# Pooling and differential-attention mixing, then a routed top-two expert layer

A Trainium2 kernel in raw Bass, and a series of changes to it. Each change is traced through the code, then its result is given.

SP streams weight blocks through four-slot rings; ACT copies each mixing block, and three quarters of each expert block, to an F32R high part, the DVE subtracts to get the low part, and PE multiplies both into the eight-bank PSUM tensor `bank`. As the last mixing tiles finish the DVE adds the residual into `h`, PE transposes `h` by way of `bank`, ACT copies it to `hT`, and PE forms router logits that the DVE turns into two expert choices and weights per token. Each pass over expert pairs gathers tokens with one-hot matmuls on `sel`, runs gate, up and down products, and scatters the rows to `y_tok` through Pool before a last normalisation. SBUF tensors sit at fixed offsets given to `at` and share bytes over time. Counted semaphores order the engines, and `Chain` makes the DVE wait for its own earlier steps.

## The inputs

The reference program's inputs, by name, type and shape:

~~~text
x: float32 [1, 256, 2048]
rel_bias_table: float32 [32, 8]
norm_mix_gain: float32 [1, 2048]
w_in: float32 [1, 2048, 4096]
w_merge_gate: float32 [1, 2048, 4096]
b_merge_gate: float32 [1, 4096]
pool_mix: float32 [1, 4, 256, 256]
pool_scale: float32 [1, 1024]
w_up_pool: float32 [1, 1024, 2048]
lambda_q1: float32 [1, 64]
lambda_k1: float32 [1, 64]
lambda_q2: float32 [1, 64]
lambda_k2: float32 [1, 64]
subln_gain: float32 [1, 128]
w_up_attn: float32 [1, 1024, 2048]
w_out: float32 [1, 2048, 2048]
norm_ffn_gain: float32 [1, 2048]
w_router_group: float32 [1, 2048, 4]
b_router_group: float32 [1, 4]
w_router_expert: float32 [1, 4, 2048, 8]
b_router_expert: float32 [1, 4, 8]
w_expert_gate: float32 [1, 32, 2048, 512]
w_expert_up: float32 [1, 32, 2048, 512]
w_expert_down: float32 [1, 32, 512, 2048]
final_norm_gain: float32 [2048]
~~~

## The kernel

This version passes the check below. Parts that the changes do not touch are left out, as marked.

~~~python
from contextlib import ExitStack
import concourse.bass as bass
from concourse import mybir
F32 = mybir.dt.float32
F32R = mybir.dt.float32r
I32 = mybir.dt.int32
U32 = mybir.dt.uint32
ALU = mybir.AluOpType
ACT = mybir.ActivationFunctionType
AX = mybir.AxisListType.X
P = 128
TOK = 256
TT = TOK // P
D = 2048
KT = D // P
BLK = 1024
BANK = 512
RING = 4
UNIT = 4096
POOL_W = 1024
WINDOWS = (2, 4, 8, 16)
HEADS = 8
DH = 64
NEG = -1e30
EPS = 1e-6
LAMBDA_INIT = 0.2
N_GROUPS = 4
N_EXP = 32
F_EXP = 512
CAP = 64
PAIRS = N_EXP // 2
PASSES = TOK // CAP
PAIR_UNITS = 12
HALF = 2 * BLK
MIX_UNITS = 96
AHEAD = 4
NG = 3
NQ = 4
FILLS = KT // 2
BIG = 1000.0
class Chain:
    def __init__(self, eng, sem):
        self.eng, self.sem, self.base, self.k, self.outer = eng, sem, 0, 0, []
    def step(self, ins):
        ins.then_inc(self.sem, 1)
        self.k += 1
    def settle(self):
        self.eng.wait_ge(self.sem, self.base + self.k)
    def enter(self, i, steps):
        self.outer.append((self.base, self.k, steps))
        self.base, self.k = self.base + self.k + i * steps, 0
    def leave(self, count):
        base, k, steps = self.outer.pop()
        assert self.k == steps, (self.k, steps)
        self.base, self.k = base, k + count * steps
def pair_units():
    return ([(k, e, h) for e in range(2) for k in ("gate", "up") for h in range(2)]
            + [("down", e, h) for e in range(2) for h in range(2)])
def build(nc, t):
    with ExitStack() as ctx:
        def sem(name):
            return ctx.enter_context(nc.semaphore(name))
        ctx.enter_context(nc.sbuf_tensor("fence", [P, 207 * 256], F32))
        first = 16512
        def at(name, kib, shape, dtype=F32):
            size = 4
            for n in shape[1:]:
                size *= n
            assert kib * 1024 + size <= 207 * 1024
            return nc.alloc_sbuf_tensor_at(name, shape, dtype, offset=first + int(kib * 1024))
# ... lines 71 to 100 left out
        o_sq = at("o_sq", 199, [P, TT, P])
        mixT_hi = at("mixT_hi", 64, [P, 8, TOK], F32R)
        mixT_lo = at("mixT_lo", 72, [P, 8, TOK], F32R)
        oT_hi = at("oT_hi", 144, [P, 8, TOK], F32R)
        oT_lo = at("oT_lo", 152, [P, 8, TOK], F32R)
        merged = at("merged", 80, [P, TT, D])
        x_again = at("x_again", 96, [P, TT, D])
        mergT_hi = at("mergT_hi", 64, [P, KT, TOK], F32R)
        mergT_lo = at("mergT_lo", 112, [P, KT, TOK], F32R)
        h = at("h", 144, [P, TT, D])
        ident = at("ident", 200, [P, P])
        iota = at("iota", 200.5, [P, P])
        w_rout = at("w_rout", 201, [P, KT, 36])
        small = at("small", 203.5, [P, 224])
        tri = at("tri", 204.5, [P, P])
        ones = at("ones", 205, [P, P])
        gain_ffn = at("gain_ffn", 188, [P, D])
        hg = at("hg", 80, [P, TT, D])
        hT = at("hT", 166, [P, KT, TOK])
        sq2_junk = at("sq2_junk", 196, [P, BLK])
        rt = at("rt", 160, [P, TT, 8, 36])
        hn_hi = at("hn_hi", 112, [P, TT, KT, P], F32R)
        hn_lo = at("hn_lo", 128, [P, TT, KT, P], F32R)
        xg = at("xg", 64, [P, 2 * KT, 2, CAP], F32R)
        w_hi = at("w_hi", 80, [P, NQ, 1024], F32R)
        w_lo = at("w_lo", 96, [P, NQ, 1024], F32R)
        sel = at("sel", 163, [P, TT, P], F32R)
        sel12 = at("sel12", 164, [P, TT, 2, P])
        part = at("part", 166, [CAP, BANK])
        g_sb = at("g_sb", 168, [CAP, BANK])
        u_sb = at("u_sb", 170, [CAP, BANK])
        silu_g = at("silu_g", 172, [CAP, BANK])
        hid = at("hid", 174, [CAP, BANK])
        y_part = at("y_part", 176, [CAP, 2 * BANK])
        hidT = at("hidT", 180, [P, 2, 4, P], F32R)
        y_sb = at("y_sb", 188, [P, D])
        slot_row = at("slot_row", 196, [P, 1], U32)
# ... lines 138 to 167 left out
        bank = ctx.enter_context(nc.psum_tensor("bank", [P, 8, BANK], F32))
# ... lines 169 to 211 left out
        def unit_count(s, u):
            return (s * (PAIR_UNITS // RING) + (u // RING + 1)) * 16
# ... lines 214 to 222 left out
        def _(sp):
            for tt in range(TT):
                sp.dma_start(x_in[:, tt, :], t["x"][tt * P:(tt + 1) * P, :]).then_inc(x_ld[tt], 16)
            def rows2(w, j, c0):
                return w[j * 2 * P:(j + 1) * 2 * P, bass.ds(c0, BLK)].rearrange("(t p) n -> p t n", p=P)
            def m_load(slot, src):
                sp.dma_start(mring[:, slot, :].rearrange("p (k n) -> p k n", n=BLK), src).then_inc(m_landed[slot], 16)
            for j in range(8):
                if j >= RING:
# ... lines 232 to 242 left out
            for w, nblk, nj in (("w_up_pool", 2, 4), ("w_up_attn", 2, 4), ("w_out", 2, 8)):
                for b in range(nblk):
                    for j in range(nj):
                        sp.wait_ge(m_lo_ok, 2 * (m - RING) + 2)
                        m_load(m % RING, rows2(t[w], j, b * BLK))
                        m += 1
            def load(slot, src, cols):
                sp.dma_start(ring[:, slot, :].rearrange("p (k n) -> p k n", n=cols), src).then_inc(landed[slot], 16)
            sp.wait_ge(m_used, 2 * MIX_UNITS)
            sp.sem_inc(unit_free, RING)
            def pair(step, q):
                for u, (kind, e, half) in enumerate(units):
                    sp.wait_ge(unit_free, step * PAIR_UNITS + (u + 1))
                    expert = bass.ds(q * 2 + e, 1)
                    if kind == "down":
                        src = t["w_e_down"][expert, :, half * BLK:(half + 1) * BLK].rearrange(
                            "e (k p) n -> p (e k) n", p=P)
                        load(u % RING, src, BLK)
                    else:
                        src = t["w_e_" + kind][expert].rearrange("e (p k) n -> p (e k) n", p=P)
                        load(u % RING, src[:, half * 8:(half + 1) * 8, :], F_EXP)
# ... lines 264 to 300 left out
            def pair(s, q):
                pool.wait_ge(y_free, s * 4 + 4)
                pool.sem_inc(held, 1)
                pool.indirect_dma_start(t["y_tok"], bass.IndirectOffsetOnAxis(ap=slot_row[:], axis=0), y_sb[:], None,
                                        bounds_check=2 * TOK - 1, oob_is_err=False).then_inc(y_st, 16)
                pool.wait_ge(y_st, s * 16 + 16)
                pool.sem_inc(ysb_free, 1)
# ... lines 308 to 312 left out
        def _(pe):
# ... lines 314 to 317 left out
            def transposes(src, f, out_bank, done):
                for i in range(2):
                    for tt in range(TT):
                        c = (2 * f + i) * P
                        last = nc.tensor.transpose(bank[:, out_bank, i * TOK + tt * P:i * TOK + (tt + 1) * P],
                                                   src[:, tt, c:c + P], ident[:])
                last.then_inc(done, 1)
# ... lines 325 to 328 left out
            for f in range(8):
                transposes(x_in, f, f, xT_ps)
            def tile(base, i, hi, lo, k, head, tail, bank0, wait_bank=None):
                b = i % AHEAD
                pe.wait_ge(m_lo_ok, base + (i + 1))
                for c in range(2):
                    cols = slice(c * BANK, (c + 1) * BANK)
                    for tt in range(TT):
                        if wait_bank:
                            wait_bank(2 * c + tt)
                        toks, out = slice(tt * P, (tt + 1) * P), bank[:, bank0 + 2 * c + tt, :]
                        mm(out, hi[:, k, toks], m_hi[:, b, cols], start=head, stop=False)
                        mm(out, lo[:, k, toks], m_hi[:, b, cols], start=False, stop=False)
                        last = mm(out, hi[:, k, toks], m_lo[:, b, cols], start=False, stop=tail)
                last.then_inc(m_used, 1)
# ... lines 344 to 356 left out
            for i in range(4):
                mm(bank[:, i, :], flip[:], hankel[:, 2 * i:2 * i + 2, :], start=True, stop=True).then_inc(flip_ps, 1)
            pe.wait_ge(pool_ld, 32)
            pe.wait_ge(emptied_a, 12)
# ... lines 361 to 397 left out
            def head_values(n, head):
# ... lines 399 to 401 left out
                mm(bank[:, 4, P:2 * P], amapT[:, P:2 * P], v[0], start=True, stop=False)
                mm(bank[:, 4, P:2 * P], amapT[:, 2 * P:3 * P], v[1], start=False, stop=True).then_inc(o_ps, 1)
            def head_out_transpose(n):
                pe.wait_ge(on_ok, n)
                for tt in range(TT):
                    last = nc.tensor.transpose(bank[:, 7, tt * P:(tt + 1) * P], o_n[:, tt, :], ident[:])
                last.then_inc(oT_ps, 1)
            with pe.Fori(0, 4) as b:
                for k in range(KT):
# ... lines 411 to 422 left out
                    tile(b * 16 + 64, k, xT_hi, xT_lo, k, k == 0, k == KT - 1, 0,
                         (lambda i: pe.wait_ge(low_free, b * 4 + (i + 1))) if k == 0 else None)
                head_out_transpose(b * 2 + 2)
            base = 8 * KT
            pe.wait_ge(low_free, 20)
            pe.wait_ge(mix_lo_ok, 1)
            for b in range(4):
# ... lines 430 to 434 left out
                for k in range(8):
# ... lines 436 to 440 left out
                            transposes(merged, f, f, mT_ps)
                    tile(base, 8 * b + k, hi, lo, k, k == 0, k == 7, 4 * (b % 2),
                         (lambda i: pe.wait_ge(up_free, 4 * (b - 2) + i + 1)) if b >= 2 and k == 0 else None)
            pe.wait_ge(mT_lo_ok, 4)
            for b in range(2):
                for k in range(KT):
                    if b == 0 and k == 4:
                        pe.wait_ge(merged_ok, 2)
                        for f in range(4, 8):
                            transposes(merged, f, f, mT_ps)
                    if b == 0 and k == 8:
                        pe.wait_ge(mT_lo_ok, 8)
                    if b == 1 and k == 8:
                        pe.wait_ge(h_ok, 4)
                        for f in range(4):
                            transposes(h, f, f, hT_ps)
                    tile(base, 32 + 16 * b + k, mergT_hi, mergT_lo, k, k == 0, k == KT - 1, 4 * b)
            pe.wait_ge(hT_ok, 4)
            pe.wait_ge(rout_ld, 80)
            for k in range(KT):
                if k == 5:
                    pe.wait_ge(h_ok, 8)
                    for f in range(4, 8):
                        transposes(h, f, f, hT_ps)
                if k >= 8 and k % 2 == 0:
                    pe.wait_ge(hT_ok, k // 2 + 1)
                for tt in range(TT):
                    last = mm(bank[:, 2 + tt, 0:36], hT[:, k, tt * P:(tt + 1) * P], w_rout[:, k, :],
                              start=k == 0, stop=k == KT - 1)
            last.then_inc(logit_ps, 1)
            pe.wait_ge(mask_ok, 1)
            mask = rt[:, :, 6, 0:32]
            mm(bank[:, 5, 0:32], tri[:], mask[:, 0, :], start=True, stop=True)
            mm(bank[:, 5, 32:64], ones[:], mask[:, 0, :], start=True, stop=False)
            mm(bank[:, 5, 32:64], tri[:], mask[:, 1, :], start=False, stop=True)
            mm(bank[:, 5, 64:96], ones[:], mask[:, 0, :], start=True, stop=False)
            mm(bank[:, 5, 64:96], ones[:], mask[:, 1, :], start=False, stop=True).then_inc(rank_ps, 1)
            def gather_part(f, part_i, out_bank):
                for i in range(2):
                    c = part_i * 256 + i * P
                    for tt in range(TT):
                        last = mm(bank[:, out_bank, c:c + P], (hn_hi, hn_lo)[part_i][:, tt, 2 * f + i, :],
                                  sel[:, tt, :], start=tt == 0, stop=tt == TT - 1)
                return last
            def gather_fill(f):
                gather_part(f, 0, 7)
                gather_part(f, 1, 7).then_inc(gath_ps, 1)
            pe.wait_ge(rowno_ld, 16)
            pe.wait_ge(hi_ok, TT)
            pe.wait_ge(sel_ok, 1)
            for f in range(FILLS):
                gather_part(f, 0, f)
            pe.wait_ge(lo_ok, TT)
            for f in range(FILLS):
                gather_part(f, 1, f).then_inc(gath_ps, 1)
            pe.sem_inc(split_free, NQ)
            def pair(s, _):
                for u, (kind, e, half) in enumerate(units):
                    slot = u % RING
                    if u == 0:
                        pe.wait_ge(gath_a, s * 4 + 4)
                        pe.wait_ge(gath_d, s * 4 + 4)
                    if u == 8:
                        pe.wait_ge(hidT_lo, s * 2 + 1)
                        pe.wait_ge(sel_ok, s + 2)
                    if u == 10:
                        pe.wait_ge(hidT_lo, s * 2 + 2)
                    if u >= 10:
                        pe.wait_ge(y_free, s * 4 + (u - 9))
                    if u >= 8:
                        f = 2 * (u - 8)
                        pe.wait_ge(gath_d, s * 4 + (4 + f // 2))
                        gather_fill(f)
                    pe.wait_ge(landed[slot], unit_count(s, u))
                    def tile(i, moving_hi, moving_lo):
                        if kind == "down":
                            k, c = i // 2, i % 2
                            stat_op, out = hidT[:, e, k, :], bank[:, 2 + 2 * half + c, :]
                            head, tail = k == 0, k == 3
                        else:
                            k = 8 * half + i
                            stat_op, out = xg[:, 2 * k + e, :, :], bank[:, 0 if kind == "gate" else 1, :]
                            head, tail = k == 0, k == KT - 1
                        if moving_hi is None:
                            return mm(out, stat_op.bitcast(F32), ring[:, slot, i * BANK:(i + 1) * BANK],
                                      start=head, stop=tail)
                        mm(out, stat_op, moving_hi, start=head, stop=False)
                        return mm(out, stat_op, moving_lo, start=False, stop=tail)
                    for g in range(NG):
                        n = s * (PAIR_UNITS * NG) + (u * NG + g + 1)
                        b = (u * NG + g) % NQ
                        pe.wait_ge(w_lo_ok, n)
                        for i in range(2):
                            last = tile(2 * g + i, w_hi[:, b, i * BANK:(i + 1) * BANK], w_lo[:, b, i * BANK:(i + 1) * BANK])
                        last.then_inc(split_free, 1)
                    if u >= 8:
                        f = 2 * (u - 8) + 1
                        pe.wait_ge(gath_a, s * 4 + (4 + (f + 1) // 2))
                        gather_fill(f)
                    for i in range(2 * NG, 8):
                        if i == 7 and u in (4, 8):
                            pe.wait_ge(hid_ok, s * 2 + (u // 4))
                        last = tile(i, None, None)
                    last.then_inc(unit_free, 1)
                    if u == 2:
                        for tt in range(TT):
                            for j in range(2):
                                last = mm(bank[:, 6, 0:1], sel12[:, tt, j, :], row_of[:, tt, j:j + 1],
                                          start=tt + j == 0, stop=tt + j == TT)
                        last.then_inc(slot_ps, 1)
                    if u in (4, 8):
                        for k in range(4):
                            last = nc.tensor.transpose(bank[:, 6, k * CAP:(k + 1) * CAP], hid[:, k * P:(k + 1) * P],
                                                       ident[0:CAP, 0:CAP])
                        last.then_inc(hidT_ps, 1)
# ... lines 556 to 559 left out
        def _(act):
# ... lines 561 to 566 left out
            act.dma_start(subln, t["subln"]).then_inc(sm_ld, 16)
            act.dma_start(gain_fT, t["gain_fT"]).then_inc(sm_ld, 16)
            act.dma_start(lam_in[:], t["lam"].partition_broadcast(P)).then_inc(lam_ld, 16)
            act.dma_start(flip[:], t["c_flip"]).then_inc(flip_ld, 16)
            act.sem_inc(emptied_a, 4)
            act.sem_inc(bank7_free, 1)
            for tt in range(TT):
                act.wait_ge(x_ld[tt], 16)
                f(sq_junk[:, tt, :], x_in[:, tt, :], ACT.Square, accum_out=stat[:, tt:tt + 1]).then_inc(ssq1, 1)
            act.wait_ge(var1, 1)
            f(stat[:, 4:6], stat[:, 2:4], ACT.Sqrt).then_inc(std1, 1)
            act.wait_ge(inv1, 1)
            f(x_in[:, 0, :], x_in[:, 0, :], ACT.Copy, scale=stat[:, 6:7]).then_inc(xs_ok, 1)
            act.wait_ge(sm_ld, 64)
            def split(base, i, first=False):
# ... lines 582 to 585 left out
                f(m_hi[:, i % AHEAD, :], mring[:, (i // 2) % RING, (i % 2) * BLK:(i % 2 + 1) * BLK],
                  ACT.Copy).then_inc(m_hi_ok, 1)
            for b in range(8):
                act.wait_ge(xT_ps, b + 1)
# ... lines 590 to 599 left out
            with act.Fori(0, 2) as b:
                for i in range(AHEAD, 2 * KT + AHEAD):
                    split(b * 32, i)
                    if i % KT == AHEAD - 1:
                        half = i // KT - 1
                        act.wait_ge(m_used, b * 32 + KT * (half + 1))
                        for tt in range(TT):
                            f(proj[:, tt, bass.ds(b * (2 * BLK) + half * BLK, BANK)], bank[:, 4 * half + tt, :],
                              ACT.Copy).then_inc(emptied_a, 1)
            for b in range(4):
                act.wait_ge(pooled_ps, b + 1)
                f(pooledT[:, 2 * b:2 * b + 2, :].rearrange("p k n -> p (k n)"), bank[:, 4 + b, :],
                  ACT.Copy).then_inc(pooledT_ok, 1)
            act.wait_ge(emptied_d, 12)
            act.wait_ge(emptied_a, 12)
            def stage(n, head):
                for a, scale in ((0, float(DH) ** -0.5), (1, 1.0)):
                    last = f(qk[:, a, :, :], proj[:, :, bass.ds(head * P + (1 + a) * BLK, P)], ACT.Copy, scale=scale)
                last.then_inc(staged, 1)
            with act.Fori(0, 4) as b:
                stage(b * 2 + 1, b * 2)
                for i in range(AHEAD, KT + AHEAD):
# ... lines 622 to 624 left out
                    if point == 0:
                        act.wait_ge(qkT_ps, n)
                        f(qkT[:].rearrange("p a n -> p (a n)"), bank[:, 4, :], ACT.Copy).then_inc(qkT_ok, 1)
                    if point == 2:
                        act.wait_ge(nmax_ok, n)
# ... lines 630 to 635 left out
                    if point == 4:
                        act.wait_ge(aT_ps, n)
                        f(amapT[:], bank[:, 7, 0:3 * P], ACT.Copy).then_inc(aT_ok, 1)
                    if point == 5:
                        act.wait_ge(o_ps, n)
# ... lines 641 to 648 left out
                    if point == 7:
                        act.wait_ge(oT_ps, n)
                        f(oT[:, bass.ds(head, 1), :].rearrange("p a n -> p (a n)"), bank[:, 7, 0:TOK], ACT.Copy,
                          scale=gain_o).then_inc(bank7_free, 1)
                act.wait_ge(low_free, b * 4 + 8)
                cols = bass.ds(b * BLK, BLK)
                f(gates[:, :, cols], gates[:, :, cols], ACT.Sigmoid).then_inc(sig_ok, 1)
            act.wait_ge(m_used, 8 * KT)
            for i in range(2):
                f(mixT_hi[:, 4 * i:4 * i + 4, :], mixedT[:, 4 * i:4 * i + 4, :], ACT.Copy).then_inc(mix_hi_ok, 1)
            def high_transposed(f0):
                for g in range(f0, f0 + 4):
                    act.wait_ge(mT_ps, g + 1)
                    f(mergT_hi[:, 2 * g:2 * g + 2, :].rearrange("p k n -> p (k n)"), bank[:, g, :],
                      ACT.Copy).then_inc(mT_hi_ok, 1)
            def h_transposed(f0):
                for g in range(f0, f0 + 4):
                    act.wait_ge(hT_ps, g + 1)
                    for i in range(2):
                        k = 2 * g + i
                        last = f(hT[:, k, :], bank[:, g, i * TOK:(i + 1) * TOK], ACT.Copy, scale=gain_fT[:, k:k + 1])
                    last.then_inc(hT_ok, 1)
            def squares(b):
                for tt in range(TT):
                    j = 2 * b + tt
                    act.wait_ge(h_ok, 4 * b + 2 * tt + 2)
                    if j:
                        act.wait_ge(ssq2, j)
                    f(sq2_junk[:], h[:, tt, b * BLK:(b + 1) * BLK], ACT.Square,
                      accum_out=ssq_h[:, j:j + 1]).then_inc(ssq2, 1)
            for i in range(AHEAD, 64):
                split(8 * KT, i)
                if i == 9:
                    act.wait_ge(bank7_free, HEADS + 1)
                    f(oT_hi[:], oT[:], ACT.Copy).then_inc(oT_hi_ok, 1)
                if i == 28 + AHEAD - 1:
                    high_transposed(0)
                if i == 36 + AHEAD - 1:
                    high_transposed(4)
# ... lines 688 to 693 left out
            act.wait_ge(var2, 1)
            f(stat[:, 12:14], stat[:, 10:12], ACT.Sqrt).then_inc(std2, 1)
            act.wait_ge(inv2, 1)
            act.wait_ge(hg_ok, 2 * TT)
            for tt in range(TT):
                f(hn_hi[:, tt, :, :], hg[:, tt, :].rearrange("p (q k) -> p k q", k=KT), ACT.Copy,
                  scale=stat[:, 14 + tt:15 + tt]).then_inc(hi_ok, 1)
            act.wait_ge(gdiff, 1)
            f(rt[:, :, 1, 0:4], rt[:, :, 1, 0:4], ACT.Exp).then_inc(gexp, 1)
            act.wait_ge(mdiff, 1)
            f(stat[:, 20:22], stat[:, 18:20], ACT.Exp).then_inc(mexp, 1)
            def gather_out(f_i, n, b=7):
                act.wait_ge(gath_ps, n)
                src = bank[:, b, :].rearrange("p (a c s) -> p a c s", a=2, s=CAP)
                f(xg[:, 4 * f_i:4 * f_i + 4, :, :].rearrange("p c a s -> p a c s"), src, ACT.Copy).then_inc(gath_a, 1)
            for f_i in range(0, FILLS, 2):
                gather_out(f_i, f_i + 1, f_i)
            def pair(s, q):
                def after(u):
                    kind, e, half = units[u]
                    n = s * 2 + (e + 1)
                    done = s * PAIR_UNITS + (RING + u + 1)
                    if kind == "gate" and half == 1:
                        act.wait_ge(unit_free, done)
                        f(part[:], bank[CAP:P, 0, :], ACT.Copy).then_inc(g_part, 1)
                    if kind == "up" and half == 1:
                        act.wait_ge(g_sum, n)
                        f(silu_g[:], g_sb[:], ACT.Silu)
                        act.wait_ge(unit_free, done)
                        f(part[:], bank[CAP:P, 1, :], ACT.Copy).then_inc(u_part, 1)
                    if u in (4, 8):
                        act.wait_ge(hidT_ps, s * 2 + (u // 4))
                        f(hidT[:, u // 4 - 1, :, 0:CAP], bank[:, 6, 0:4 * CAP].rearrange("p (k s) -> p k s", s=CAP),
                          ACT.Copy).then_inc(hidT_hi, 1)
                    if kind == "down":
                        act.wait_ge(unit_free, done)
                        if u > 8:
                            act.wait_ge(y_free, s * 4 + (u - 8))
                        f(y_part[:], bank[CAP:P, 2 + 2 * half:4 + 2 * half, :].rearrange("p b n -> p (b n)"),
                          ACT.Copy).then_inc(y_part_ok, 1)
                for u in range(PAIR_UNITS):
                    act.wait_ge(landed[u % RING], unit_count(s, u))
                    for g in range(NG):
                        b = (u * NG + g) % NQ
                        act.wait_ge(split_free, s * (PAIR_UNITS * NG) + (u * NG + g + 1))
                        f(w_hi[:, b, :], ring[:, u % RING, g * 1024:(g + 1) * 1024], ACT.Copy).then_inc(w_hi_ok, 1)
                    if u >= 8:
                        f_i = 2 * (u - 8)
                        gather_out(f_i, s * FILLS + (FILLS + f_i + 1))
                    if u:
                        after(u - 1)
                after(PAIR_UNITS - 1)
# ... lines 746 to 748 left out
            for tt in range(TT):
                act.wait_ge(res_ok, tt + 1)
                if tt:
                    act.wait_ge(ssq3, tt)
                f(sq3_junk[:], h[:, tt, :], ACT.Square, accum_out=stat[:, 24 + tt:25 + tt]).then_inc(ssq3, 1)
                act.wait_ge(var3, tt + 1)
                f(stat[:, 28 + tt:29 + tt], stat[:, 26 + tt:27 + tt], ACT.Sqrt).then_inc(std3, 1)
        @block.vector
        def _(dve):
            v = nc.vector
            chain = Chain(dve, dve_c)
            def step(ins):
                chain.step(ins)
                chain.settle()
# ... lines 763 to 766 left out
            def inverse_rms(ssq_sem, c, var_sem, std_sem, inv_sem, width, n):
                dve.wait_ge(ssq_sem, n)
                v.tensor_scalar(stat[:, c + 2:c + 4], stat[:, c:c + 2], 1.0 / width, EPS, ALU.mult, ALU.add).then_inc(var_sem, 1)
                dve.wait_ge(std_sem, 1)
                v.reciprocal(stat[:, c + 6:c + 8], stat[:, c + 4:c + 6]).then_inc(inv_sem, 1)
            inverse_rms(ssq1, 0, var1, std1, inv1, D, TT)
            dve.wait_ge(x_ld[1], 16)
            dve.wait_ge(inv1, 1)
            v.tensor_scalar(x_in[:, 1, :], x_in[:, 1, :], stat[:, 7:8], None, ALU.mult).then_inc(xs_ok_d, 1)
            dve.wait_ge(sm_ld, 64)
            step(v.tensor_scalar(gain_o, subln, 1.0 - LAMBDA_INIT, None, ALU.mult))
            dve.wait_ge(lam_ld, 16)
            lam_v = lam_in[:].rearrange("p (a b) n -> p a b n", b=2)
            step(v.tensor_tensor(lam_prod[:], lam_v[:, :, 0, :], lam_v[:, :, 1, :], ALU.mult))
            v.tensor_reduce(lam_s[:, 0:2], lam_prod[:], AX, ALU.add).then_inc(lam_dot, 1)
            def split(base, i):
                dve.wait_ge(m_hi_ok, base + (i + 1))
                v.tensor_tensor(m_lo[:, i % AHEAD, :], mring[:, (i // 2) % RING, (i % 2) * BLK:(i % 2 + 1) * BLK],
                                m_hi[:, i % AHEAD, :].bitcast(F32), ALU.subtract).then_inc(m_lo_ok, 1)
# ... lines 786 to 821 left out
            with dve.Fori(0, 4) as b:
                chain.enter(b, 10)
                for i in range(AHEAD, KT + AHEAD):
# ... lines 825 to 827 left out
                    if point == 1:
# ... lines 829 to 835 left out
                        v.tensor_reduce(nmax[:, 0:2], probs[:, :, 0:P], AX, ALU.max, negate=True)
                        v.tensor_reduce(nmax[:, 2:4], probs[:, :, P:3 * P], AX, ALU.max, negate=True).then_inc(nmax_ok, 1)
                    if point == 3:
                        dve.wait_ge(p_ok, n)
# ... lines 840 to 845 left out
                        v.scalar_tensor_tensor(out=amap[:, P:3 * P], in0=probs[:, 0, P:3 * P], scalar=inv[:, 2:3],
                                               in1=amap[:, P:3 * P], op0=ALU.mult, op1=ALU.add).then_inc(a_ok, 1)
                    if point == 5:
                        dve.wait_ge(ssq_ok, n)
                        v.tensor_scalar(var_o, ssq_o, 1.0 / P, EPS, ALU.mult, ALU.add).then_inc(var_ok, 1)
                        dve.wait_ge(std_ok, n)
                        step(v.reciprocal(inv_o, std_o))
# ... lines 853 to 871 left out
            def merge(b):
                dve.wait_ge(m_used, 8 * KT + 8 * (b + 1))
                col0 = (b % 2) * BLK
                for c in range(2):
                    for tt in range(TT):
                        col = col0 + c * BANK
                        src = bank[:, 4 * (b % 2) + 2 * c + tt, :]
                        if b < 2:
                            v.tensor_tensor(merged[:, tt, col:col + BANK], src, gates[:, tt, col:col + BANK],
                                            ALU.mult).then_inc(up_free, 1)
                        else:
                            gate = gates[:, tt, D + col:D + col + BANK]
                            v.tensor_tensor(gate, src, gate, ALU.mult).then_inc(up_free, 1)
                if b >= 2:
                    dve.wait_ge(up_free, 4 * (b + 1))
# ... lines 887 to 897 left out
            def residual(b):
                dve.wait_ge(m_used, 8 * KT + 32 + KT * (b + 1))
                for tt in range(TT):
                    for c in range(2):
                        col = b * BLK + c * BANK
                        v.tensor_tensor(h[:, tt, col:col + BANK], bank[:, 4 * b + 2 * c + tt, :],
                                        x_again[:, tt, col:col + BANK], ALU.add).then_inc(h_ok, 1)
                for tt in range(TT):
                    dve.wait_ge(h_ok, 4 * b + 2 * tt + 2)
                    cols = slice(b * BLK, (b + 1) * BLK)
                    v.tensor_tensor(hg[:, tt, cols], h[:, tt, cols], gain_ffn[:, cols], ALU.mult).then_inc(hg_ok, 1)
            for i in range(AHEAD, 64):
                split(8 * KT, i)
# ... lines 911 to 914 left out
                    dve.wait_ge(bank7_free, HEADS + 1)
                if i < 36 and i % 8 == AHEAD - 1 and i > AHEAD:
                    merge(i // 8 - 1)
                if i == 28 + AHEAD - 1:
                    low_transposed(0)
                if i == 36 + AHEAD - 1:
                    low_transposed(4)
                    dve.wait_ge(x2_ld, 16)
                    dve.wait_ge(gffn_ld, 16)
                if i == 48 + AHEAD - 1:
                    residual(0)
            residual(1)
            dve.wait_ge(ssq2, 4)
            step(v.tensor_tensor(stat[:, 8:10], ssq_h[:, 0:2], ssq_h[:, 2:4], ALU.add))
            inverse_rms(ssq2, 8, var2, std2, inv2, D, 4)
            dve.wait_ge(inv2, 1)
            dve.wait_ge(logit_ps, 1)
            for tt in range(TT):
                chain.step(v.scalar_tensor_tensor(out=rt[:, tt, 0, 0:36], in0=bank[:, 2 + tt, 0:36],
                                                  scalar=stat[:, 14 + tt:15 + tt], in1=b_rout, op0=ALU.mult, op1=ALU.add))
            chain.settle()
            def wide(x, n):
                return x.rearrange("p (t a) -> p t a", a=1).to_broadcast([P, TT, n])
            def first_of(vals, top, n, tmp, idx, hot):
                step(v.tensor_reduce(top, vals, AX, ALU.max))
                step(v.tensor_tensor(tmp, vals, wide(top, n), ALU.is_equal))
                cols = iota[:, 0:n].rearrange("p (a n) -> p a n", a=1).to_broadcast([P, TT, n])
                step(v.scalar_tensor_tensor(out=tmp, in0=tmp, scalar=-BIG, in1=cols, op0=ALU.mult, op1=ALU.add))
                step(v.tensor_reduce(idx, tmp, AX, ALU.min))
                step(v.tensor_tensor(hot, tmp, wide(idx, n), ALU.is_equal))
            gtop, gidx = stat[:, 0:2], stat[:, 2:4]
            top1, idx1, top2, idx2 = top12[:, :, 0], idx12[:, :, 0], top12[:, :, 1], idx12[:, :, 1]
            ghot = rt[:, :, 2, 0:4]
            first_of(rt[:, :, 0, 0:4], gtop, 4, rt[:, :, 1, 0:4], gidx, ghot)
            v.tensor_tensor(rt[:, :, 1, 0:4], rt[:, :, 0, 0:4], wide(gtop, 4), ALU.subtract).then_inc(gdiff, 1)
            step(v.tensor_scalar(ghot, ghot, -NEG, NEG, ALU.mult, ALU.add))
            elog = rt[:, :, 3, 0:32]
            for tt in range(TT):
                ins = v.tensor_tensor(rt[:, tt, 3, 0:32].rearrange("p (g e) -> p g e", g=N_GROUPS),
                                      rt[:, tt, 0, 4:36].rearrange("p (g e) -> p g e", g=N_GROUPS),
                                      rt[:, tt, 2, 0:4].rearrange("p (g a) -> p g a", a=1).to_broadcast([P, N_GROUPS, 8]),
                                      ALU.add)
                chain.step(ins)
            chain.settle()
            hot1, hot2, both, tmp = rt[:, :, 4, 0:32], rt[:, :, 5, 0:32], rt[:, :, 6, 0:32], rt[:, :, 7, 0:32]
            first_of(elog, top1, 32, tmp, idx1, hot1)
            step(v.scalar_tensor_tensor(out=elog, in0=hot1, scalar=3 * NEG, in1=elog, op0=ALU.mult, op1=ALU.add))
            first_of(elog, top2, 32, tmp, idx2, hot2)
            v.tensor_tensor(both, hot1, hot2, ALU.add).then_inc(mask_ok, 1)
            v.tensor_tensor(stat[:, 18:20], top2, top1, ALU.subtract).then_inc(mdiff, 1)
            dve.wait_ge(rank_ps, 1)
            step(v.tensor_reduce(stat[:, 26:27], bank[:, 5, 64:96], AX, ALU.max))
            step(v.tensor_copy(count[:], stat[:, 26:27]))
            for tt in range(TT):
                rank_row = bank[:, 5, 32 * tt:32 * tt + 32].rearrange("p (a e) -> p a e", a=1).to_broadcast([P, 2, 32])
                chain.step(v.tensor_tensor(rt[:, tt, 4:6, 0:32], rank_row, rt[:, tt, 4:6, 0:32], ALU.mult))
            step(v.tensor_scalar(code[:], idx12, BIG, float(CAP), ALU.add, ALU.mult))
            step(v.tensor_reduce(rank12, rt[:, :, 4:6, 0:32], AX, ALU.add))
            step(v.tensor_tensor(code[:], code[:], rank12, ALU.add))
            step(v.tensor_scalar(over12, rank12, float(CAP), None, ALU.is_ge))
            for p in range(2, PASSES):
                step(v.scalar_tensor_tensor(out=over12, in0=rank12, scalar=float(p * CAP), in1=over12,
                                            op0=ALU.is_ge, op1=ALU.add))
            step(v.scalar_tensor_tensor(out=code[:], in0=over12, scalar=float(PAIRS * P - CAP), in1=code[:],
                                        op0=ALU.mult, op1=ALU.add))
            def one_hot():
                for tt in range(TT):
                    for j in range(2):
                        last = v.tensor_scalar(sel12[:, tt, j, :], iota[:], code[:, tt, j:j + 1], None, ALU.is_equal)
                step(last)
                v.tensor_tensor(sel[:], sel12[:, :, 0, :], sel12[:, :, 1, :], ALU.add).then_inc(sel_ok, 1)
            one_hot()
            for tt in range(TT):
                dve.wait_ge(hi_ok, tt + 1)
                v.scalar_tensor_tensor(out=hn_lo[:, tt, :, :], in0=hg[:, tt, :].rearrange("p (q k) -> p k q", k=KT),
                                       scalar=stat[:, 14 + tt:15 + tt], in1=hn_hi[:, tt, :, :].bitcast(F32),
                                       op0=ALU.mult, op1=ALU.subtract).then_inc(lo_ok, 1)
            dve.wait_ge(gexp, 1)
            step(v.tensor_reduce(stat[:, 22:24], rt[:, :, 1, 0:4], AX, ALU.add))
            step(v.reciprocal(stat[:, 22:24], stat[:, 22:24]))
            dve.wait_ge(mexp, 1)
            step(v.tensor_scalar(stat[:, 24:26], stat[:, 20:22], 1.0, None, ALU.add))
            step(v.reciprocal(stat[:, 24:26], stat[:, 24:26]))
            step(v.tensor_tensor(topw[:, :, 0], stat[:, 24:26], stat[:, 22:24], ALU.mult))
            step(v.tensor_tensor(topw[:, :, 1], topw[:, :, 0], stat[:, 20:22], ALU.mult))
            def gather_out(f_i, n, b=7):
                dve.wait_ge(gath_ps, n)
                src = bank[:, b, :].rearrange("p (a c s) -> p a c s", a=2, s=CAP)
                v.tensor_copy(xg[:, 4 * f_i:4 * f_i + 4, :, :].rearrange("p c a s -> p a c s"), src).then_inc(gath_d, 1)
            for f_i in range(1, FILLS, 2):
                gather_out(f_i, f_i + 1, f_i)
            dve.wait_ge(gath_d, 4)
            dve.sem_inc(route_ok, 1)
            dve.sem_inc(ysb_free, 1)
            STEPS = 6
            def pair(s, q):
                chain.enter(q, STEPS)
                def after(u):
                    kind, e, half = units[u]
                    n = s * 2 + (e + 1)
                    if kind == "gate" and half == 1:
                        dve.wait_ge(g_part, n)
                        v.tensor_tensor(g_sb[:], bank[0:CAP, 0, :], part[:], ALU.add).then_inc(g_sum, 1)
                    if kind == "up" and half == 1:
                        dve.wait_ge(u_part, n)
                        step(v.tensor_tensor(u_sb[:], bank[0:CAP, 1, :], part[:], ALU.add))
                        v.tensor_tensor(hid[:], silu_g[:], u_sb[:], ALU.mult).then_inc(hid_ok, 1)
                    if u == 2:
                        dve.wait_ge(ysb_free, s + 1)
                        dve.wait_ge(slot_ps, s + 1)
                        step(v.tensor_scalar(slot_f[:], bank[:, 6, 0:1], 4096.0, None, ALU.add))
                        step(v.tensor_copy(slot_row[:], slot_f[:]))
                    if u in (4, 8):
                        dve.wait_ge(hidT_hi, s * 2 + (u // 4))
                        e_t = u // 4 - 1
                        v.tensor_tensor(hidT[:, e_t, :, CAP:P], bank[:, 6, 0:4 * CAP].rearrange("p (k s) -> p k s", s=CAP),
                                        hidT[:, e_t, :, 0:CAP].bitcast(F32), ALU.subtract).then_inc(hidT_lo, 1)
                    if u == 5:
                        step(v.tensor_scalar(code[:], code[:], -float(P), None, ALU.add))
                        one_hot()
                    if kind == "down":
                        dve.wait_ge(y_part_ok, s * 4 + (u - 7))
                        v.tensor_tensor(y_sb[e * CAP:(e + 1) * CAP, half * BLK:(half + 1) * BLK],
                                        bank[0:CAP, 2 + 2 * half:4 + 2 * half, :].rearrange("p b n -> p (b n)"),
                                        y_part[:], ALU.add).then_inc(y_free, 1)
                for u in range(PAIR_UNITS):
                    for g in range(NG):
                        b = (u * NG + g) % NQ
                        dve.wait_ge(w_hi_ok, s * (PAIR_UNITS * NG) + (u * NG + g + 1))
                        v.tensor_tensor(w_lo[:, b, :], ring[:, u % RING, g * 1024:(g + 1) * 1024],
                                        w_hi[:, b, :].bitcast(F32), ALU.subtract).then_inc(w_lo_ok, 1)
                    if u:
                        after(u - 1)
                    if u >= 8:
                        f_i = 2 * (u - 8) + 1
                        gather_out(f_i, s * FILLS + (FILLS + f_i + 1))
                after(PAIR_UNITS - 1)
# ... lines 1052 to 1071 left out
            for tt in range(TT):
                dve.wait_ge(ssq3, tt + 1)
                v.tensor_scalar(stat[:, 26 + tt:27 + tt], stat[:, 24 + tt:25 + tt], 1.0 / D, EPS,
                                ALU.mult, ALU.add).then_inc(var3, 1)
                dve.wait_ge(std3, tt + 1)
                v.reciprocal(stat[:, 30 + tt:31 + tt], stat[:, 28 + tt:29 + tt]).then_inc(inv3, 1)
                dve.wait_ge(inv3, tt + 1)
                v.scalar_tensor_tensor(out=h[:, tt, :], in0=h[:, tt, :], scalar=stat[:, 30 + tt:31 + tt],
                                       in1=gain_out[:], op0=ALU.mult, op1=ALU.mult).then_inc(fin_ok, 1)
def constants():
    import math
# ... lines 1083 to 1097 left out
    return {
# ... lines 1099 to 1102 left out
        "c_iota": np.tile(np.arange(P, dtype=np.float32), (P, 1)),
    }
def kernel(**inputs):
# ... lines 1106 to 1136 left out
    for name, x in laid.items():
        x = np.ascontiguousarray(x)
        arrays["in_" + name] = x
        t[name] = nc.dram_tensor("in_" + name, x.shape, mybir.dt.from_np(x.dtype), kind="ExternalInput").ap()
    t["out"] = nc.dram_tensor("out", (TOK, D), F32, kind="ExternalOutput").ap()
    t["bias_dram"] = nc.dram_tensor("bias_dram", (HEADS, BANK), F32, kind="Internal").ap()
    t["y_tok"] = nc.dram_tensor("y_tok", (2 * TOK, D), F32, kind="Internal").ap()
# ... lines 1144 to 1147 left out
~~~

## The check

Each version is built for the chip and then run in the instruction-level simulator with its race detector on. The run must end, and the outputs must be finite and agree with the reference within bounds. A version can fail by a data race (a PSUM bank conflict among them), a semaphore race, a deadlock, NaN or inf, wrong values, a read of memory that it has not written, or a refusal by the build. The simulator fills memory that was never written with NaN and refuses most reads of bytes that still belong to an earlier tile.

## Change 1, to the kernel above

This one passes the check and is taken as given; a later change starts from it.

~~~diff
--- before.py
+++ after.py
@@ -116,7 +116,7 @@
         ones = at("ones", 205, [P, P])
         gain_ffn = at("gain_ffn", 188, [P, D])
         hg = at("hg", 80, [P, TT, D])
-        hT = at("hT", 166, [P, KT, TOK])
+        hT = at("hT", 128, [P, KT, TOK])
         sq2_junk = at("sq2_junk", 196, [P, BLK])
         rt = at("rt", 160, [P, TT, 8, 36])
         hn_hi = at("hn_hi", 112, [P, TT, KT, P], F32R)
~~~

## Change 2, on top of change 1

~~~diff
--- before.py
+++ after.py
@@ -456,16 +456,15 @@
                             transposes(h, f, f, hT_ps)
                     tile(base, 32 + 16 * b + k, mergT_hi, mergT_lo, k, k == 0, k == KT - 1, 4 * b)
             pe.wait_ge(hT_ok, 4)
+            pe.wait_ge(h_ok, 8)
+            for f in range(4, 8):
+                transposes(h, f, f - 4, hT_ps)
             pe.wait_ge(rout_ld, 80)
             for k in range(KT):
-                if k == 5:
-                    pe.wait_ge(h_ok, 8)
-                    for f in range(4, 8):
-                        transposes(h, f, f, hT_ps)
-                if k >= 8 and k % 2 == 0:
+                if k % 2 == 0:
                     pe.wait_ge(hT_ok, k // 2 + 1)
                 for tt in range(TT):
-                    last = mm(bank[:, 2 + tt, 0:36], hT[:, k, tt * P:(tt + 1) * P], w_rout[:, k, :],
+                    last = mm(bank[:, 4 + 2 * tt, 0:36], hT[:, k, tt * P:(tt + 1) * P], w_rout[:, k, :],
                               start=k == 0, stop=k == KT - 1)
             last.then_inc(logit_ps, 1)
             pe.wait_ge(mask_ok, 1)
@@ -475,24 +474,19 @@
             mm(bank[:, 5, 32:64], tri[:], mask[:, 1, :], start=False, stop=True)
             mm(bank[:, 5, 64:96], ones[:], mask[:, 0, :], start=True, stop=False)
             mm(bank[:, 5, 64:96], ones[:], mask[:, 1, :], start=False, stop=True).then_inc(rank_ps, 1)
-            def gather_part(f, part_i, out_bank):
-                for i in range(2):
-                    c = part_i * 256 + i * P
-                    for tt in range(TT):
-                        last = mm(bank[:, out_bank, c:c + P], (hn_hi, hn_lo)[part_i][:, tt, 2 * f + i, :],
-                                  sel[:, tt, :], start=tt == 0, stop=tt == TT - 1)
-                return last
-            def gather_fill(f):
-                gather_part(f, 0, 7)
-                gather_part(f, 1, 7).then_inc(gath_ps, 1)
+            def gather_fill(f, out_bank=7):
+                for part_i, src in enumerate((hn_hi, hn_lo)):
+                    for i in range(2):
+                        c = part_i * 256 + i * P
+                        for tt in range(TT):
+                            last = mm(bank[:, out_bank, c:c + P], src[:, tt, 2 * f + i, :], sel[:, tt, :],
+                                      start=tt == 0, stop=tt == TT - 1)
+                last.then_inc(gath_ps, 1)
+            pe.wait_ge(lo_ok, TT)
             pe.wait_ge(rowno_ld, 16)
-            pe.wait_ge(hi_ok, TT)
             pe.wait_ge(sel_ok, 1)
             for f in range(FILLS):
-                gather_part(f, 0, f)
-            pe.wait_ge(lo_ok, TT)
-            for f in range(FILLS):
-                gather_part(f, 1, f).then_inc(gath_ps, 1)
+                gather_fill(f, f)
             pe.sem_inc(split_free, NQ)
             def pair(s, _):
                 for u, (kind, e, half) in enumerate(units):
@@ -666,7 +660,7 @@
                     act.wait_ge(hT_ps, g + 1)
                     for i in range(2):
                         k = 2 * g + i
-                        last = f(hT[:, k, :], bank[:, g, i * TOK:(i + 1) * TOK], ACT.Copy, scale=gain_fT[:, k:k + 1])
+                        last = f(hT[:, k, :], bank[:, g % 4, i * TOK:(i + 1) * TOK], ACT.Copy, scale=gain_fT[:, k:k + 1])
                     last.then_inc(hT_ok, 1)
             def squares(b):
                 for tt in range(TT):
@@ -930,7 +924,7 @@
             dve.wait_ge(inv2, 1)
             dve.wait_ge(logit_ps, 1)
             for tt in range(TT):
-                chain.step(v.scalar_tensor_tensor(out=rt[:, tt, 0, 0:36], in0=bank[:, 2 + tt, 0:36],
+                chain.step(v.scalar_tensor_tensor(out=rt[:, tt, 0, 0:36], in0=bank[:, 4 + 2 * tt, 0:36],
                                                   scalar=stat[:, 14 + tt:15 + tt], in1=b_rout, op0=ALU.mult, op1=ALU.add))
             chain.settle()
             def wide(x, n):
@@ -962,6 +956,14 @@
             first_of(elog, top2, 32, tmp, idx2, hot2)
             v.tensor_tensor(both, hot1, hot2, ALU.add).then_inc(mask_ok, 1)
             v.tensor_tensor(stat[:, 18:20], top2, top1, ALU.subtract).then_inc(mdiff, 1)
+            dve.wait_ge(gexp, 1)
+            step(v.tensor_reduce(stat[:, 22:24], rt[:, :, 1, 0:4], AX, ALU.add))
+            step(v.reciprocal(stat[:, 22:24], stat[:, 22:24]))
+            dve.wait_ge(mexp, 1)
+            step(v.tensor_scalar(stat[:, 24:26], stat[:, 20:22], 1.0, None, ALU.add))
+            step(v.reciprocal(stat[:, 24:26], stat[:, 24:26]))
+            step(v.tensor_tensor(topw[:, :, 0], stat[:, 24:26], stat[:, 22:24], ALU.mult))
+            step(v.tensor_tensor(topw[:, :, 1], topw[:, :, 0], stat[:, 20:22], ALU.mult))
             dve.wait_ge(rank_ps, 1)
             step(v.tensor_reduce(stat[:, 26:27], bank[:, 5, 64:96], AX, ALU.max))
             step(v.tensor_copy(count[:], stat[:, 26:27]))
@@ -989,14 +991,6 @@
                 v.scalar_tensor_tensor(out=hn_lo[:, tt, :, :], in0=hg[:, tt, :].rearrange("p (q k) -> p k q", k=KT),
                                        scalar=stat[:, 14 + tt:15 + tt], in1=hn_hi[:, tt, :, :].bitcast(F32),
                                        op0=ALU.mult, op1=ALU.subtract).then_inc(lo_ok, 1)
-            dve.wait_ge(gexp, 1)
-            step(v.tensor_reduce(stat[:, 22:24], rt[:, :, 1, 0:4], AX, ALU.add))
-            step(v.reciprocal(stat[:, 22:24], stat[:, 22:24]))
-            dve.wait_ge(mexp, 1)
-            step(v.tensor_scalar(stat[:, 24:26], stat[:, 20:22], 1.0, None, ALU.add))
-            step(v.reciprocal(stat[:, 24:26], stat[:, 24:26]))
-            step(v.tensor_tensor(topw[:, :, 0], stat[:, 24:26], stat[:, 22:24], ALU.mult))
-            step(v.tensor_tensor(topw[:, :, 1], topw[:, :, 0], stat[:, 20:22], ALU.mult))
             def gather_out(f_i, n, b=7):
                 dve.wait_ge(gath_ps, n)
                 src = bank[:, b, :].rearrange("p (a c s) -> p a c s", a=2, s=CAP)
~~~

The change puts the later `h` transposes into banks 0 to 3, the logits into banks 4 and 6, both gather parts into one `gather_fill` after `lo_ok`, and the `topw` steps before the `rank_ps` wait. Two things are to be checked: whether each reused bank is emptied before PE rewrites it, and whether `topw` and its inputs stay intact across the rank and `code` steps.

`pe.wait_ge(hT_ok, 4)` follows ACT's copies out of banks 0 to 3, and only then does `transposes(h, f, f - 4, hT_ps)` refill them. `pe.wait_ge(h_ok, 8)` follows all eight residual reads, freeing banks 4 to 7 for logits and ranks. ACT reads the refill as `bank[:, g % 4, ...]`, and PE's `hT_ok` wait reaches 8 at k = 14. The DVE settles its reads of banks 4, 6 and 5 before `sel_ok`, which PE awaits before `gather_fill`. `lo_ok` 2 implies `hi_ok` 2, because the DVE waits for it. The Trainium skill's page "PSUM — Partial Sum Buffer" says a group's first matmul clears bits, not data, so finished groups share a bank.

The `topw` steps read `rt[:, :, 1, 0:4]` after `gexp` and `stat[:, 20:22]` after `mexp`; `gdiff` and `mdiff` are already sent, so ACT can supply both. Every step settles. The later rank and `code` steps write `stat[:, 26:27]`, `count`, planes 4 and 5 of `rt`, `rank12`, `over12` and `code`; the inputs, plane 1 and columns 18 to 25, are already consumed. `topw` is another tensor; its offset is among the lines left out.

Verdict: it passes the check.

Result: the version passed the check.

## Change 3, on top of change 2

~~~diff
--- before.py
+++ after.py
@@ -116,7 +116,7 @@
         ones = at("ones", 205, [P, P])
         gain_ffn = at("gain_ffn", 188, [P, D])
         hg = at("hg", 80, [P, TT, D])
-        hT = at("hT", 128, [P, KT, TOK])
+        hT = at("hT", 166, [P, KT, TOK])
         sq2_junk = at("sq2_junk", 196, [P, BLK])
         rt = at("rt", 160, [P, TT, 8, 36])
         hn_hi = at("hn_hi", 112, [P, TT, KT, P], F32R)
@@ -456,15 +456,16 @@
                             transposes(h, f, f, hT_ps)
                     tile(base, 32 + 16 * b + k, mergT_hi, mergT_lo, k, k == 0, k == KT - 1, 4 * b)
             pe.wait_ge(hT_ok, 4)
-            pe.wait_ge(h_ok, 8)
-            for f in range(4, 8):
-                transposes(h, f, f - 4, hT_ps)
             pe.wait_ge(rout_ld, 80)
             for k in range(KT):
-                if k % 2 == 0:
+                if k == 5:
+                    pe.wait_ge(h_ok, 8)
+                    for f in range(4, 8):
+                        transposes(h, f, f, hT_ps)
+                if k >= 8 and k % 2 == 0:
                     pe.wait_ge(hT_ok, k // 2 + 1)
                 for tt in range(TT):
-                    last = mm(bank[:, 4 + 2 * tt, 0:36], hT[:, k, tt * P:(tt + 1) * P], w_rout[:, k, :],
+                    last = mm(bank[:, 2 + tt, 0:36], hT[:, k, tt * P:(tt + 1) * P], w_rout[:, k, :],
                               start=k == 0, stop=k == KT - 1)
             last.then_inc(logit_ps, 1)
             pe.wait_ge(mask_ok, 1)
@@ -660,7 +661,7 @@
                     act.wait_ge(hT_ps, g + 1)
                     for i in range(2):
                         k = 2 * g + i
-                        last = f(hT[:, k, :], bank[:, g % 4, i * TOK:(i + 1) * TOK], ACT.Copy, scale=gain_fT[:, k:k + 1])
+                        last = f(hT[:, k, :], bank[:, g, i * TOK:(i + 1) * TOK], ACT.Copy, scale=gain_fT[:, k:k + 1])
                     last.then_inc(hT_ok, 1)
             def squares(b):
                 for tt in range(TT):
@@ -956,14 +957,6 @@
             first_of(elog, top2, 32, tmp, idx2, hot2)
             v.tensor_tensor(both, hot1, hot2, ALU.add).then_inc(mask_ok, 1)
             v.tensor_tensor(stat[:, 18:20], top2, top1, ALU.subtract).then_inc(mdiff, 1)
-            dve.wait_ge(gexp, 1)
-            step(v.tensor_reduce(stat[:, 22:24], rt[:, :, 1, 0:4], AX, ALU.add))
-            step(v.reciprocal(stat[:, 22:24], stat[:, 22:24]))
-            dve.wait_ge(mexp, 1)
-            step(v.tensor_scalar(stat[:, 24:26], stat[:, 20:22], 1.0, None, ALU.add))
-            step(v.reciprocal(stat[:, 24:26], stat[:, 24:26]))
-            step(v.tensor_tensor(topw[:, :, 0], stat[:, 24:26], stat[:, 22:24], ALU.mult))
-            step(v.tensor_tensor(topw[:, :, 1], topw[:, :, 0], stat[:, 20:22], ALU.mult))
             dve.wait_ge(rank_ps, 1)
             step(v.tensor_reduce(stat[:, 26:27], bank[:, 5, 64:96], AX, ALU.max))
             step(v.tensor_copy(count[:], stat[:, 26:27]))
@@ -991,6 +984,14 @@
                 v.scalar_tensor_tensor(out=hn_lo[:, tt, :, :], in0=hg[:, tt, :].rearrange("p (q k) -> p k q", k=KT),
                                        scalar=stat[:, 14 + tt:15 + tt], in1=hn_hi[:, tt, :, :].bitcast(F32),
                                        op0=ALU.mult, op1=ALU.subtract).then_inc(lo_ok, 1)
+            dve.wait_ge(gexp, 1)
+            step(v.tensor_reduce(stat[:, 22:24], rt[:, :, 1, 0:4], AX, ALU.add))
+            step(v.reciprocal(stat[:, 22:24], stat[:, 22:24]))
+            dve.wait_ge(mexp, 1)
+            step(v.tensor_scalar(stat[:, 24:26], stat[:, 20:22], 1.0, None, ALU.add))
+            step(v.reciprocal(stat[:, 24:26], stat[:, 24:26]))
+            step(v.tensor_tensor(topw[:, :, 0], stat[:, 24:26], stat[:, 22:24], ALU.mult))
+            step(v.tensor_tensor(topw[:, :, 1], topw[:, :, 0], stat[:, 20:22], ALU.mult))
             def gather_out(f_i, n, b=7):
                 dve.wait_ge(gath_ps, n)
                 src = bank[:, b, :].rearrange("p (a c s) -> p a c s", a=2, s=CAP)
~~~

The change returns `hT` to 166 KiB, the later transposes to banks 4 to 7, PE's logit matmuls to banks 2 and 3, and the `topw` steps to after `hn_lo`. Two things are to be checked: whether `residual(1)` has emptied banks 4 to 7 before the transposes refill them, and whether the DVE step that fills `rt[:, tt, 0, 0:36]` reads the banks holding the logits.

`residual(1)` reads `bank[:, 4 * b + 2 * c + tt, :]` with b = 1, which is banks 4 to 7, and each read increments `h_ok`. With the four from `residual(0)` the count is 8, and PE passes `pe.wait_ge(h_ok, 8)` at k == 5 before `transposes(h, f, f, hT_ps)` refills those banks. The refill is ordered.

PE now accumulates the logits with `mm(bank[:, 2 + tt, 0:36], ...)`, so they stand in bank 2 for the first token tile and bank 3 for the second. The DVE step still takes `in0=bank[:, 4 + 2 * tt, 0:36]`, banks 4 and 6. Those hold the transposes for f = 4 and f = 6: in columns 0 to 35 lie features 1024 to 1151 and 1536 to 1663 of tokens 0 to 35.

ACT's copies from both banks ended before PE's `hT_ok` wait of 8 at k = 14, and thus before `logit_ps`, so the read is ordered and finite. It puts transposed activations into `rt[:, tt, 0, 0:36]` as logits. Expert choices and weights follow from them, so tokens go to wrong experts and the output is wrong.

Verdict: it gives wrong values.

Result: the version gave wrong values.

~~~text
output 0 (1, 256, 2048): relative error 8.421e-01 (under 2e-2 is asked for); farthest at (0, 172, 1062): -9.971982955932617 for 27.029632568359375
~~~

## Change 4, on top of change 2

~~~diff
--- before.py
+++ after.py
@@ -924,7 +924,7 @@
             dve.wait_ge(inv2, 1)
             dve.wait_ge(logit_ps, 1)
             for tt in range(TT):
-                chain.step(v.scalar_tensor_tensor(out=rt[:, tt, 0, 0:36], in0=bank[:, 4 + 2 * tt, 0:36],
+                chain.step(v.scalar_tensor_tensor(out=rt[:, tt, 0, 0:36], in0=bank[:, 2 + tt, 0:36],
                                                   scalar=stat[:, 14 + tt:15 + tt], in1=b_rout, op0=ALU.mult, op1=ALU.add))
             chain.settle()
             def wide(x, n):
~~~

The change makes the DVE step that fills `rt[:, tt, 0, 0:36]` read `bank[:, 2 + tt, 0:36]` in place of `bank[:, 4 + 2 * tt, 0:36]`. Two things are to be checked: whether the banks read are those in which PE accumulated the logits before `logit_ps`, and whether ACT's `h_transposed` reads and PE's `gather_fill` writes of those banks are ordered around this read.

PE accumulates the logits with `mm(bank[:, 4 + 2 * tt, 0:36], ...)`, so at `logit_ps` they stand in banks 4 and 6. The edited step takes `in0=bank[:, 2 + tt, 0:36]`, banks 2 and 3. PE last wrote those in `transposes(h, f, f - 4, hT_ps)` for f = 6 and f = 7. With i = 0 and tt = 0, columns 0 to 35 of bank 2 hold features 1536 to 1663 of tokens 0 to 35, and those of bank 3 hold features 1792 to 1919 of the same tokens. Partitions there count features, while `rt` expects tokens.

Ordering is intact. ACT's copies for g = 6 and 7 raise `hT_ok` to 8, PE waits for 8 at k = 14, and `logit_ps` comes later. `gather_fill` rewrites banks 2 and 3 only after `sel_ok`, which the DVE sends after `chain.settle()` has covered this read.

The step therefore reads finite, settled data that are not logits. It scales them, adds `b_rout` and stores them in `rt[:, tt, 0, 0:36]`. Groups, experts and weights are chosen from them, so tokens are routed wrongly and the output has wrong values.

Verdict: it gives wrong values.

Result: the version gave wrong values.

~~~text
output 0 (1, 256, 2048): relative error 8.372e-01 (under 2e-2 is asked for); farthest at (0, 141, 954): 24.653018951416016 for -6.852324485778809
~~~
